# A change to a kernel

A Trainium2 kernel in raw Bass. Each change is traced through the code before it is run; then its result is given, and at the end why.

## The inputs

From the reference program:

~~~python
D_MODEL = 2048
BATCH = 1
SEQ = 256
DEPTH = 2
CHUNK = 64
D_MIX = D_MODEL
N_MIXERS = 4
GROUP_W = D_MIX // N_MIXERS
LRU_HEADS = 4
LRU_BLOCK = GROUP_W // LRU_HEADS
LRU_CONV = 4
LRU_C = 8.0
SCONV_W = 3
GLA_HEADS = 4
GLA_DK = GROUP_W // (2 * GLA_HEADS)
GLA_DV = GROUP_W // GLA_HEADS
GLA_RANK = 16
GLA_TAU = 16.0
ATT_HEADS = 4
ATT_HD = GROUP_W // ATT_HEADS
ATT_PREV_CHUNKS = 8
ATT_BAND = ATT_PREV_CHUNKS + 1
REL_CLIP = 256
N_GROUPS = 4
EXPERTS_PER_GROUP = 4
N_EXPERTS = N_GROUPS * EXPERTS_PER_GROUP
TOP_K = 2
D_EXPERT = D_MODEL // 4
LN_EPS = 1e-5
RMS_EPS = 1e-6
DN_ALPHA = (2 * DEPTH) ** 0.25
DN_BETA = (8 * DEPTH) ** -0.25
IN_SPLITS = (GROUP_W, GROUP_W,
             GROUP_W, GROUP_W, GROUP_W,
             GLA_HEADS * GLA_DK, GLA_HEADS * GLA_DK, GROUP_W, GROUP_W, GLA_RANK,
             GROUP_W, GROUP_W, GROUP_W)
D_IN = sum(IN_SPLITS)
SPLIT_POINTS = tuple(int(p) for p in np.cumsum(IN_SPLITS)[:-1])
~~~

The reference program's inputs, by name, type and shape:

~~~text
x: float32 [1, 256, 2048]
ln0_g: float32 [2048]
ln0_b: float32 [2048]
w_in: float32 [2, 2048, 5648]
conv_a_w: float32 [2, 4, 512]
conv_a_b: float32 [2, 512]
lru_wa: float32 [2, 4, 128, 128]
lru_ba: float32 [2, 512]
lru_wx: float32 [2, 4, 128, 128]
lru_bx: float32 [2, 512]
lru_lam: float32 [2, 512]
conv_b_w: float32 [2, 3, 512]
gla_wa2: float32 [2, 16, 256]
gla_ba2: float32 [2, 256]
gla_norm_w: float32 [2, 512]
att_rel_bias: float32 [2, 4, 513]
w_out: float32 [2, 2048, 2048]
ln1_g: float32 [2, 2048]
ln1_b: float32 [2, 2048]
w_rg: float32 [2, 2048, 4]
b_rg: float32 [2, 4]
w_re: float32 [2, 2048, 16]
b_re: float32 [2, 16]
w_gate: float32 [2, 16, 2048, 512]
w_up: float32 [2, 16, 2048, 512]
w_down: float32 [2, 16, 512, 2048]
ln2_g: float32 [2, 2048]
ln2_b: float32 [2, 2048]
~~~

## The kernel

This version passes the check below. Parts that the changes do not touch are left out, as marked.

~~~python
from contextlib import ExitStack
import itertools
import numpy as np
import concourse.bass as bass
from concourse import mybir
F32 = mybir.dt.float32
F32R = mybir.dt.float32r
I32 = mybir.dt.int32
U32 = mybir.dt.uint32
ALU = mybir.AluOpType
ACT = mybir.ActivationFunctionType
AX = mybir.AxisListType
P = 128
# ... lines 14 to 17 left out
W_IN = [("cqk", 2560), ("ax", 0), ("cv", 3072), ("dq", 4112), ("dk", 4624), ("cg", 3584), ("dv", 5136),
# ... lines 19 to 28 left out
        self.sem, self.per_layer = sem, per_layer
    def at(self, layer, k):
        return layer * self.per_layer + k
def trunk(nc, x, ln0_g, ln0_b, w_in, conv_a_w, conv_a_b, lru_wa, lru_ba, lru_wx, lru_bx, lru_lam, conv_b_w,
          gla_wa2, gla_ba2, gla_norm_w, att_rel_bias, w_out, ln1_g, ln1_b, w_rg, b_rg, w_re, b_re,
          w_gate, w_up, w_down, ln2_g, ln2_b, out):
    _, T, D = x.shape
    L, E = w_gate.shape[0], w_gate.shape[1]
    F = w_gate.shape[3]
    KD = D // P
    KF = F // P
    NT = T // P
    CH = 64
    HEADS = 4
    G = w_rg.shape[2]
    NR = G + E
    NB_MAX = 2 * T // BLK + E
    N_IN = len(W_IN)
    N_OUT = D // 512
    NQ = 4 * (N_IN + N_OUT)
    UNITS = 6
# ... lines 50 to 57 stand in the diff
    LRU_C, TAU = 8.0, 16.0
    ctx = ExitStack()
    with ctx:
        def sb(name, shape, dt=F32):
            return ctx.enter_context(nc.sbuf_tensor(name, shape, dt))
        def semaphore(name):
            return ctx.enter_context(nc.semaphore(name))
        def signal(name, per_layer):
            return Signal(semaphore(name), per_layer)
        h = sb("h", [P, NT, D])
        room_at = (nc.sbuf_base + 31) // 32 * 32
# ... lines 69 to 75 stand in the diff
            return room[:, (96 + kib) * KB:(96 + kib) * KB + words]
        def unit(kib):
            return area(kib, 1024)
        def late(kib, words):
            return room[:, (64 + kib) * KB:(64 + kib) * KB + words]
        def blocks(ap, n):
            return ap.rearrange("p (b t) -> p b t", b=n)
        hT_hi = part("hT_hi", [P, KD, T], arena_at)
        hT_lo = part("hT_lo", [P, KD, T], arena_at + 16 * 1024)
        w_hi = [part(f"w_hi_{i}", [P, 4, 512], at) for i, at in enumerate(
            (arena_at + 32 * 1024, arena_at + 40 * 1024, ring_at + 48 * 1024, ring_at + 56 * 1024))]
        w_lo = [part(f"w_lo_{i}", [P, 4, 512], ring_at + 8 * 1024 * i) for i in range(UNITS)]
        hT = late(0, KD * T).rearrange("p (k t) -> p k t", k=KD)
        r_u, r_r, r_i, r_t = (late(4 * i, 1024) for i in range(4))
        mixT = late(16, KD * T).rearrange("p (k t) -> p k t", k=KD)
        gb_in = late(16, 2 * D).rearrange("p (m n) -> p m n", m=2)
        c_qk, a_qT, b_c = unit(48), unit(48), unit(48)
        c_aT, c_wa2 = area(52, T), area(53, 256)
        c_wca = area(54, KD * 32).rearrange("p (k r) -> p k r", k=KD)
        c_sq, b_p = unit(52), unit(52)
        a_PT = blocks(area(52, HEADS * 384), HEADS)
# ... lines 97 to 99 left out
        r_g, a_H = unit(60), area(62, 1024)
        r_x, a_kT, b_h = unit(66), unit(66), unit(66)
        r_w = area(70, 1024).rearrange("p (m h j) -> p m h j", m=2, h=HEADS)
        r_d = unit(70)
        c_keT = area(74, 512).rearrange("p (t c) -> p t c", t=NT)
        c_scT = blocks(unit(76), 8)
        a_P = blocks(area(74, HEADS * 384), HEADS)
# ... lines 107 to 111 left out
        mix_lo = {k: part(f"mix_lo_{k}", [P, 4, T], arena_at + b * 1024) for k, (_, b) in mix_at.items()}
        gain_1 = area(56, D)
        wr = area(64, KD * 32).rearrange("p (k n) -> p k n", k=KD)
        hT_r = area(48, KD * T).rearrange("p (k t) -> p k t", k=KD)
        wb = area(66, KD * 32).rearrange("p (k n) -> p k n", k=KD)
        wb_sum = area(68, 32)
        lgp = area(82, T)
        h_k = area(66, NT * D).rearrange("p (t k q) -> p t k q", t=NT, k=KD)
        xrow, xe = area(64, 512), area(85, 512)
        y_hi, y_lo = part("y_hi", [P, 512], arena_at + 48 * 1024), part("y_lo", [P, 512], arena_at + 52 * 1024)
        shift_rows = area(54, 512)
        place = part("place", [P, T], arena_at + 50 * 1024)
        marked, weighed = (area(51, 4 * BLK)[:, i * NT * BLK:(i + 1) * NT * BLK].rearrange("p (t s) -> p t s", t=NT)
                           for i in range(2))
        slot_weight = area(51, 4 * BLK + 1)[:, 4 * BLK:4 * BLK + 1]
        wide = area(74, D)
        hmid, sgate, hmT = area(82, P), area(82, 2 * P)[:, P:2 * P], area(87, 2 * P)[:, P:2 * P]
        hot = area(87, NT * BLK).rearrange("p (t s) -> p t s", t=NT)
# ... lines 130 to 136 stand in the diff
        sp = sb("sp", [P, 4, L * 4])
        lnc = sb("lnc", [P, 1 + 2 * L, 2, KD])
        fold = sb("fold", [P, 32])
        below = sb("below", [P, 4, 4])
        iota = sb("iota", [P, BLK])
        limits = sb("limits", [P, T // BLK - 1])
        slot_of = sb("slot_of", [P, 1])
        stats = sb("stats", [P, NT, 4, 6])
        mv = sb("mv", [P, NT, 2])
        rstd = sb("rstd", [P, NT, 2])
        sums, mean_neg, eps_col = sb("sums", [P, NT, 5]), sb("mean_neg", [P, NT]), sb("eps_col", [P, 1])
        nmax, rsum = sb("nmax", [P, 2, HEADS]), sb("rsum", [P, 2, HEADS])
        blast = sb("blast", [P, 8])
        br = sb("br", [P, NR])
        def small(at, shape):
            n = int(np.prod(shape))
            ap = area(83, 512)[:, at:at + n]
            if len(shape) == 2:
# ... lines 155 to 168 left out
        tab = small(426, (3, 16))
# ... lines 170 to 173 left out
        t32 = sb("t32", [P, 2, NT, 16])
        hot_2 = sb("hot_2", [P, 2, NT, BLK])
        over = sb("over", [P, 16, T // BLK - 1])
        carry = sb("carry", [P, 1])
        tabi = sb("tabi", [P, 6, 16], I32)
        first_key = sb("first_key", [P, 16])
        ps = ctx.enter_context(nc.psum_tensor("ps", [P, 8, 512], F32))
# ... lines 181 to 184 left out
        def slot_words(u):
            at = SLOT_KIB[u % SLOTS]
# ... lines 187 to 191 left out
        w_loaded = [semaphore(f"w_loaded_{i}") for i in range(UNITS)]
        w_rounded, w_split, w_used = (signal(n, NQ) for n in ("w_rounded", "w_split", "w_used"))
# ... lines 194 to 196 left out
        mask_ready = signal("mask_ready", 1)
# ... lines 198 to 204 left out
        consts = semaphore("consts")
# ... lines 206 to 215 left out
        z_evac = signal("z_evac", 2 * (N_IN - 1))
        out_first, res_add = signal("out_first", 1), signal("res_add", 2 * N_OUT)
        att_scores, att_max, att_exp, att_prob = (signal(n, 1) for n in ("att_scores", "att_max", "att_exp", "att_prob"))
# ... lines 219 to 230 left out
        mix_rounded, mix_split = signal("mix_rounded", 4), signal("mix_split", 4)
# ... lines 232 to 242 left out
        hot_ready, xrow_done, xrow_ready, xT_done, xe_ready, gu_done, sg_ready, hm_ready, hmT_done, hmT_ready = (
            semaphore(n) for n in ("hot_ready", "xrow_done", "xrow_ready", "xT_done", "xe_ready", "gu_done",
                                   "sg_ready", "hm_ready", "hmT_done", "hmT_ready"))
        y_done, y_ready, place_ready, sc_done, added = (
            semaphore(n) for n in ("y_done", "y_ready", "place_ready", "sc_done", "added"))
        gu_quarter, y_half = [semaphore(f"gu_quarter_{i}") for i in range(3)], semaphore("y_half")
        block = ctx.enter_context(nc.Block())
        def expert_row(eng, row, e):
            lo, hi = {0: (1, T // BLK), 1: (0, 4096), 2: (0, E - 1), 3: (1, 4096), 4: (E, NB_MAX), 5: (E - 1, 4096)}[row]
# ... lines 252 to 259 left out
            for name, ap in (("conv_a_b", conv_a_b), ("lru_ba", lru_ba), ("lru_bx", lru_bx), ("lru_lam", lru_lam),
                             ("gla_ba2", gla_ba2), ("gla_norm_w", gla_norm_w)):
                r0, n = ROWS[name]
                eng.dma_start(par_rows[l * NROWS + r0:l * NROWS + r0 + n, :],
                              ap[l].rearrange("(b c) -> b c", c=P)).then_inc(par_loaded, 16)
        @block.sync
        def _(eng):
            def load_quarter(l, n):
                s, q = n // 4, n % 4
                if s < N_IN:
                    c0 = W_IN[s][1]
                    src = w_in[l, :, c0:c0 + 512].rearrange("(p k) n -> p k n", k=KD)[:, 4 * q:4 * q + 4, :]
                else:
                    c0, k0 = (s - N_IN) * 512, MIX_K[q]
                    src = w_out[l, :, c0:c0 + 512].rearrange("(k p) n -> p k n", p=P)[:, k0:k0 + 4, :]
                if n >= UNITS:
                    eng.wait_ge(w_used.sem, w_used.at(l, n - UNITS + 1))
                eng.dma_start(w_raw(n % UNITS), src).then_inc(w_loaded[n % UNITS], 16)
# ... lines 278 to 290 stand in the diff
                            src = ((ln1_g, ln1_b), (ln2_g, ln2_b))[v % 2][m][v // 2]
                            eng.dma_start(lnc[:, v + 1, m, :], src.rearrange("(p k) -> p k", k=KD)).then_inc(lnc_loaded, 16)
                    for m in range(1, L):
                        load_parameters(eng, m)
                eng.wait_ge(pads_ready, l + 1)
                for c in range(4):
                    eng.dma_start(c_wa2[32 * c:32 * c + RANK, :], gla_wa2[l]).then_inc(small_loaded.sem, 16)
                eng.dma_start(c_wca[:, :, 0:RANK], w_in[l, :, C_A:C_A + RANK].rearrange("(p k) n -> p k n", k=KD)
                              ).then_inc(small_loaded.sem, 16)
                load_vectors(*((ln0_g, ln0_b) if l == 0 else (ln2_g[l - 1], ln2_b[l - 1])))
            expert_regs = {}
            def weights(w, l, e):
                if e < FIXED:
                    return w[l, e]
                return w.rearrange("l e a b -> (l e) a b")[bass.ds(l * E + expert_regs["number"], 1)
                                                           ].rearrange("o a b -> (o a) b")
            def load_unit(l, u):
                e, i = u // PER_E, u % PER_E
                if u == SLOTS:
                    eng.wait_ge(rows_zero.sem, rows_zero.at(l, 1))
                    eng.dma_start(gain_1, ln1_g[l:l + 1].to_broadcast([P, D])).then_inc(gb1_loaded.sem, 16)
                    eng.dma_start(shift_rows[0:P:BLK, :], ln1_b[l].rearrange("(c n) -> c n", c=4)).then_inc(gb1_loaded.sem, 16)
                if e == FIXED and i == 0:
                    eng.wait_ge(tab_ready.sem, tab_ready.at(l, 1))
                if e >= FIXED and i == 0:
                    expert_regs["number"] = expert_row(eng, 2, e)
                if u >= SLOTS:
                    if u == SLOTS:
                        eng.wait_ge(tab_first.sem, tab_first.at(l, 1))
                    if u == SLOTS or (u - SLOTS) % PER_E == 0:
                        expert_regs["last_block"] = expert_row(eng, 3, (u - SLOTS) // PER_E)
# ... lines 322 to 334 stand in the diff
                if i < 4:
                    for m, w in enumerate((w_gate, w_up)):
                        src = weights(w, l, e).rearrange("(p k) n -> p k n", k=KD)
                        eng.dma_start(unit_gu(u)[:, m], src[:, 4 * i:4 * i + 4, :]).then_inc(unit_loaded[u % SLOTS], 16)
                else:
                    src = weights(w_down, l, e).rearrange("(k p) n -> p k n", p=P)
                    for f in range(2):
                        eng.dma_start(unit_down(u)[:, f, :], src[:, 2 * (i - 4) + f, :]
                                      ).then_inc(unit_loaded[u % SLOTS], 16)
            def load_vectors(g, b):
                for m, v in enumerate((g, b)):
                    eng.dma_start(gb_in[:, m, :], v.rearrange("(o n) -> o n", o=1).to_broadcast([P, D])
                                  ).then_inc(gb_in_loaded, 16)
            for t in range(NT):
                for i in range(2):
                    eng.dma_start(h[:, t, 1024 * i:1024 * i + 1024], x[0, t * P:t * P + P, 1024 * i:1024 * i + 1024]
                                  ).then_inc(x_loaded[t][i], 16)
            load_entry(0)
            for l in range(L):
                for m, w in enumerate((lru_wa, lru_wx)):
                    eng.dma_start(r_w[:, m, :, :], w[l].rearrange("h i j -> i h j")).then_inc(lru_loaded.sem, 16)
                for n in range(UNITS, 18):
                    load_quarter(l, n)
                eng.wait_ge(gsc_done.sem, gsc_done.at(l, 1))
                rb = att_rel_bias[l]
                src = bass.AP(tensor=rb.tensor, offset=rb.offset + P + 1,
                              ap=[[1, P], [att_rel_bias.shape[2], HEADS], [1, T]])
                eng.dma_start(blocks(a_H, HEADS), src).then_inc(bias_loaded.sem, 16)
                for n in range(18, 40):
                    load_quarter(l, n)
                    if n in AHEAD_OF:
                        load_unit(l, AHEAD_OF[n])
                eng.wait_ge(att_pT.sem, att_pT.at(l, 1))
                eng.dma_start(wr[:, :, 0:G], w_rg[l].rearrange("(p k) g -> p k g", k=KD)).then_inc(router_loaded.sem, 16)
                eng.dma_start(wr[:, :, G:NR], w_re[l].rearrange("(p k) g -> p k g", k=KD)).then_inc(router_loaded.sem, 16)
                eng.dma_start(br[:, 0:G], b_rg[l:l + 1].to_broadcast([P, G])).then_inc(router_loaded.sem, 16)
                eng.dma_start(br[:, G:NR], b_re[l:l + 1].to_broadcast([P, E])).then_inc(router_loaded.sem, 16)
                for n in range(40, NQ):
# ... lines 373 to 379 stand in the diff
                else:
                    eng.wait_ge(y_done, expert_row(eng, 3, E - 1))
                    load_vectors(ln2_g[l], ln2_b[l])
            eng.wait_ge(h_ready, NT * L + 1)
            eng.dma_start(out[0, 0:P, :], h[:, 0, :]).then_inc(stored, 16)
            for i in range(2):
                sl = slice(i * D // 2, (i + 1) * D // 2)
                eng.wait_ge(h_ready, NT * L + 2 + i)
                eng.dma_start(out[0, P:T, sl], h[:, 1, sl]).then_inc(stored, 16)
            eng.wait_ge(stored, 16 * 3)
        def var_count(n, t):
# ... lines 391 to 397 stand in the diff
            eng.memset(carry[:], 0.0)
# ... lines 399 to 406 stand in the diff
                              pattern=[[1, P]], channel_multiplier=-1)
            eng.iota(iota[:], pattern=[[1, BLK]], base=0, channel_multiplier=0,
                     allow_small_or_imprecise_dtypes=True)
            eng.iota(limits[:], pattern=[[BLK, T // BLK - 1]], base=BLK, channel_multiplier=0,
                     allow_small_or_imprecise_dtypes=True)
            eng.iota(first_key[:], pattern=[[-1, 16]], base=15, channel_multiplier=0,
                     allow_small_or_imprecise_dtypes=True)
            eng.memset(below[:], 1.0)
            eng.drain()
            eng.affine_select(out=below[:], in_=below[:], compare_op=ALU.is_gt, fill=0.0, base=0,
                              pattern=[[1, 4], [-1, 4]], channel_multiplier=0)
            for e in range(FIXED):
                eng.memset(first_key[:, e:e + 1], 1000.0 * (FIXED - e))
            eng.affine_select(out=causal[:, CH:P], in_=causal[:, CH:P], compare_op=ALU.is_ge, fill=0.0, base=-CH,
                              pattern=[[0, CH]], channel_multiplier=1).then_inc(consts, 1)
            def affine(vectors):
                for t in range(NT):
                    eng.tensor_tensor(h[:, t, :], h[:, t, :], vectors[:, 0, :], ALU.mult)
# ... lines 425 to 427 left out
            for l in range(L):
# ... lines 429 to 431 left out
                eng.memset(blocks(a_H, HEADS)[0:CH, :, 0:CH], NEG).then_inc(mask_ready.sem, 1)
                eng.wait_ge(gb_in_loaded, 32 * (l + 1))
                eng.wait_ge(w_used.sem, w_used.at(l, 21))
# ... lines 435 to 440 left out
        def _(eng):
            def round_w(l, n):
                if n >= 4:
                    eng.wait_ge(w_used.sem, w_used.at(l, n - 3))
                eng.wait_ge(w_loaded[n % UNITS], 16 * (l * (NQ // UNITS) + n // UNITS + 1))
                eng.activation(w_hi[n % 4][:], w_raw(n % UNITS), ACT.Copy).then_inc(w_rounded.sem, 1)
# ... lines 447 to 449 left out
            def transposed(n, c, dst):
                eng.wait_ge(xnT_done, n // 2 * 8 + c + 1)
                for k in (2 * c, 2 * c + 1):
                    last = eng.activation(dst[:, k, :], ps[:, c, (k % 2) * T:(k % 2) * T + T], ACT.Identity,
                                          bias=lnc[:, n, 1, k:k + 1], scale=lnc[:, n, 0, k:k + 1])
# ... lines 455 to 488 left out
            for l in range(L):
# ... lines 490 to 492 left out
                def evacuate(s, dst, func=ACT.Copy, scale=1.0):
                    b = 2 * (s % 2)
                    eng.wait_ge(w_used.sem, w_used.at(l, 4 * s + 4))
# ... lines 496 to 504 left out
                eng.activation(c_t1, c_t1, ACT.Exp)
                eng.drain()
                eng.activation(c_t1, c_t1, ACT.Ln, bias=1.0).then_inc(la_ln.sem, 1)
                rounds(9, 10)
                if l == 0:
                    eng.wait_ge(sp_in, 1)
                    eng.activation(sp[:, 1, :], sp[:, 1, :], ACT.Exp).then_inc(sp_exp, 1)
                rounds(10, 11)
                eng.wait_ge(bc_ready.sem, bc_ready.at(l, 1))
                eng.activation(c_qd, c_bcum, ACT.Exp, scale=1.0 / TAU)
                eng.activation(c_ki, c_bcum, ACT.Exp, scale=-1.0 / TAU)
                eng.activation(c_ke, c_t1, ACT.Exp, scale=1.0 / TAU)
                eng.activation(blast[:], c_bcum.rearrange("p (n c) -> p n c", c=CH)[:, :, CH - 1], ACT.Exp,
# ... lines 518 to 527 left out
                for m, (dst, name) in enumerate(((r_r, "lru_ba"), (r_i, "lru_bx"))):
                    for b in range(4):
                        col = ROWS[name][0] + b
                        last = eng.activation(dst[:, b * T:b * T + T], banks(4 + 2 * m, 2)[:, b * T:b * T + T],
                                              ACT.Sigmoid, bias=par[:, l, col:col + 1])
# ... lines 533 to 535 left out
                evacuate(3, a_qT, scale=float(P) ** -0.5)
# ... lines 537 to 543 left out
                for b in range(4):
                    last = eng.activation(r_r[:, b * T:b * T + T], r_r[:, b * T:b * T + T], ACT.Exp,
                                          scale=csn[:, l, b:b + 1])
                last.then_inc(at_ready.sem, 1)
                rounds(21, 24)
                eng.wait_ge(u_ready.sem, u_ready.at(l, 1))
                evacuate(4, a_kT)
                eng.wait_ge(om_ready.sem, om_ready.at(l, 1))
                eng.activation(r_t, r_t, ACT.Sqrt).then_inc(mult_ready.sem, 1)
                rounds(24, 25)
                eng.wait_ge(go_done.sem, go_done.at(l, 1))
                eng.activation(c_sq, banks(4, 2), ACT.Square).then_inc(sq_ready.sem, 1)
                eng.wait_ge(ms_done.sem, ms_done.at(l, 1))
                eng.activation(c_rs, banks(6, 2), ACT.Identity, bias=RMS_EPS, scale=1.0 / P)
                eng.drain()
                eng.activation(c_rs, c_rs, ACT.Sqrt).then_inc(ms_sqrt.sem, 1)
                rounds(25, 28)
                evacuate(5, c_g, ACT.Silu)
# ... lines 562 to 570 stand in the diff
                evacuate(6, a_v)
                rounds(32, 34)
                eng.wait_ge(gla_done.sem, gla_done.at(l, 1))
                eng.wait_ge(att_pT.sem, att_pT.at(l, 1))
                eng.activation(a_PT, ps[:, 4:8, 0:384], ACT.Copy).then_inc(att_pTs.sem, 1)
                rounds(34, 36)
                evacuate(7, r_g, ACT.Gelu_apprx_tanh)
                eng.wait_ge(h_ready, (l + 1) * NT)
                eng.wait_ge(att_o.sem, att_o.at(l, 1))
                eng.activation(mixT[:, 12:16, :].rearrange("p k t -> p (k t)"), banks(4, 2), ACT.Copy
                               ).then_inc(att_done.sem, 1)
                rounds(36, 39)
                def round_mix(k):
                    eng.activation(mix_hi[k][:], mixT[:, k:k + 4, :], ACT.Copy).then_inc(mix_rounded.sem, 1)
                round_mix(8)
                evacuate(8, b_c)
                rounds(39, 41)
                eng.wait_ge(lru_done.sem, lru_done.at(l, 1))
# ... lines 589 to 592 left out
                eng.wait_ge(w_used.sem, w_used.at(l, 4 * N_IN))
# ... lines 594 to 596 left out
                rounds(47, NQ)
# ... lines 598 to 618 left out
                eng.activation(ex, ex, ACT.Exp).then_inc(ex_ready.sem, 1)
# ... lines 620 to 625 left out
                with eng.Fori(0, nb) as j:
                    g = g0 + j
                    eng.wait_ge(gu_done, g + 1)
# ... lines 629 to 640 left out
                for t in range(NT):
# ... lines 642 to 644 left out
                    eng.activation(wide, h[:, t, :], ACT.Square, bias=mean_neg[:, t:t + 1], accum_out=sums[:, t, 4:5])
                    eng.drain()
                    eng.activation(rstd[:, t, 0:1], sums[:, t, 4:5], ACT.Sqrt, bias=eps_col[:], scale=1.0 / D
# ... lines 648 to 653 left out
        def _(eng):
            def turn(n, early):
                def part(c, t):
                    for k in (2 * c, 2 * c + 1):
                        o = (k % 2) * T + t * P
                        last = eng.transpose(ps[:, c, o:o + P], h[:, t, k:D:KD], ident[:])
# ... lines 660 to 668 left out
            def keep_busy(n, bank):
                for _ in range(n):
                    eng.matmul(ps[:, bank, 0:P], ones[:], ident[:], start=True, stop=True)
# ... lines 672 to 678 left out
            for l in range(L):
                def project(s, first, end, between=None):
# ... lines 681 to 683 left out
                    for q in range(first, end):
# ... lines 685 to 687 left out
                        for ks, o in itertools.product(parts, range(2 if name in TOKEN_MAJOR else 4)):
                            if s == 0 and o == 0:
                                eng.wait_ge(hT_split.sem, hT_split.at(l, q + 2 if q else ks[0] // 2 + 1))
                            for k in ks:
                                kk = 4 * q + k
                                hi, lo = w_hi[n % 4][:, k, :], w_lo[n % UNITS][:, k, :]
# ... lines 694 to 704 left out
                        last.then_inc(w_used.sem, 1)
                project(0, 0, 4)
                if l == 0:
                    eng.wait_ge(par_loaded, 16 * 8 * L)
                    eng.transpose(ps[:, 6, 0:L * NROWS], par_rows[0:L * NROWS, :], ident[0:L * NROWS, 0:L * NROWS]
# ... lines 710 to 724 left out
                for b in range(2):
                    for t in range(NT):
                        last = eng.transpose(ps[:, 6, t * 256 + b * P:t * 256 + b * P + P],
                                             c_ke[:, b * T + t * P:b * T + t * P + P], ident[:])
# ... lines 729 to 752 left out
                vv = blocks(c_v, NT)
# ... lines 754 to 762 left out
                def gla_head(hd):
                    b, r0 = hd // 2, (hd % 2) * 64
                    for t in range(NT):
                        c0 = b * T + t * P
                        eng.matmul(ps[:, 4 + hd % 2, c0:c0 + P], vv[:, t, hd * P:hd * P + P],
                                   c_scT[:, (hd % 2) * 4 + b * NT + t, :], start=True, stop=False)
                        for n in (2 * t, 2 * t + 1):
                            if n:
                                o0 = b * T + n * CH
                                last = eng.matmul(ps[:, 4 + hd % 2, o0:o0 + CH], c_state[r0:r0 + 64, n - 1, b, :],
                                                  c_qd[r0:r0 + 64, b * T + n * CH:b * T + n * CH + CH],
                                                  start=False, stop=(n % 2 == 1))
                    return last
                eng.wait_ge(state_ready.sem, state_ready.at(l, 1))
                gla_head(0)
                project(5, 1, 2, {(1, 1): lambda: gla_head(1)})
                gla_head(2)
                project(5, 2, 3, {(2, 1): lambda: gla_head(3).then_inc(go_done.sem, 1)})
                eng.wait_ge(sq_ready.sem, sq_ready.at(l, 1))
                for b in range(2):
                    last = eng.matmul(ps[:, 6 + b, :], ones[:], c_sq[:, b * 512:b * 512 + 512], start=True, stop=True)
# ... lines 784 to 800 stand in the diff
                for hd in range(HEADS):
                    for c in range(3):
                        last = eng.transpose(ps[:, 4 + hd, c * P:c * P + P], a_P[:, hd, c * P:c * P + P], ident[:])
                last.then_inc(att_pT.sem, 1)
                project(8, 0, 2)
                eng.wait_ge(att_pTs.sem, att_pTs.at(l, 1))
                eng.wait_ge(z_evac.sem, z_evac.at(l, 14))
                v = blocks(a_v, NT)
                for hd in range(HEADS):
                    o = ps[:, 4 + hd // 2, (hd % 2) * T:(hd % 2) * T + T]
                    eng.matmul(o, v[:, 0, hd * P:hd * P + P], a_PT[:, hd, 0:T], start=True, stop=False)
                    last = eng.matmul(o[:, P:T], v[:, 1, hd * P:hd * P + P], a_PT[:, hd, T:384], start=False, stop=True)
                last.then_inc(att_o.sem, 1)
                project(8, 2, 4)
                project(9, 0, 4)
                project(10, 0, 4)
                def turn_half(t):
                    eng.wait_ge(xn_ready[t], 2 * l + 2)
                    for b in range(4):
                        for k in range(4):
                            last = eng.transpose(ps[:, 4 - 4 * t + b, k * P:k * P + P], h[:, t, 4 * b + k:D:KD], ident[:])
# ... lines 822 to 834 left out
                for c in range(N_OUT):
                    s = N_IN + c
                    b = 2 * (s % 2)
                    if c == 0:
                        eng.wait_ge(z_evac.sem, z_evac.at(l, 2 * (N_IN - 1)))
                    elif c >= 2:
                        eng.wait_ge(res_add.sem, res_add.at(l, 2 * (c - 2) + 2))
                    def half(q, t):
# ... lines 843 to 845 left out
                        for k in range(4):
                            hi, lo = w_hi[n % 4][:, k, :], w_lo[n % UNITS][:, k, :]
# ... lines 848 to 851 left out
                    if c < N_OUT - 1:
                        for q in range(4):
                            if c == 0:
                                eng.wait_ge(mix_split.sem, mix_split.at(l, q + 1))
                            elif c == 1 and q == 0:
                                eng.wait_ge(mixb_ready.sem, mixb_ready.at(l, 2))
                            half(q, 0)
                            half(q, 1).then_inc(w_used.sem, 1)
                    else:
# ... lines 861 to 863 left out
                        for q in range(4):
                            if q == 3:
                                turn_half(0)
                            half(q, 1).then_inc(w_used.sem, 1)
                    if c == 1:
                        eng.wait_ge(wr_ready.sem, wr_ready.at(l, 1))
                        eng.matmul(ps[:, 7, 0:NR], ones[:], wb_sum[:, 0:NR], start=True, stop=True).then_inc(wb_done.sem, 1)
# ... lines 871 to 876 left out
                eng.matmul(ps[:, 1, 0:32], before[:], M[:, 2], start=True, stop=False)
                eng.matmul(ps[:, 1, 16:32], ones[:], M[:, 2, 0, :], start=False, stop=False)
                eng.matmul(ps[:, 1, 32:48], ones[:], M[:, 2, 0, :], start=False, stop=False)
                eng.matmul(ps[:, 1, 32:48], ones[:], M[:, 2, 1, :], start=False, stop=True).then_inc(ranks_done.sem, 1)
# ... lines 881 to 890 left out
                def turn_rows(ready, count, done):
                    eng.wait_ge(ready, count)
                    for q in range(4):
                        last = eng.transpose(ps[:, 3, q * P:q * P + P], xrow[:, q * P:q * P + P], ident[:])
# ... lines 895 to 909 left out
                def place_block(g):
                    eng.wait_ge(weighed_ready, g + 1)
                    for t in range(NT):
                        for c in range(4):
                            r0 = BLK * c
                            last = eng.matmul(ps[r0:r0 + BLK, 1, P + t * P:P + t * P + P], marked[:, t, :], ident[:],
                                              start=True, stop=True, tile_position=(0, r0))
                    for t in range(NT):
                        for c in range(4):
                            r0 = BLK * c
                            last = eng.matmul(ps[r0:r0 + BLK, 1, P + T:P + T + 1], weighed[:, t, :], ones[:, 0:1],
                                              start=(t == 0), stop=(t == 1), tile_position=(0, r0))
                    last.then_inc(place_done, 1)
                def expert_block(g, first_unit):
                    def loaded(u):
                        per_layer = len(range(u % SLOTS, PER_E * E, SLOTS))
# ... lines 926 to 939 left out
                    last.then_inc(gu_done, 1)
# ... lines 941 to 943 left out
                    eng.transpose(ps[:, 1, 0:P], hmid, ident[:]).then_inc(hmT_done, 1)
                    turn_rows(xrow_ready, g + 1, xT_done)
                    eng.wait_ge(hmT_ready, g + 1)
                    for f in range(KF):
# ... lines 948 to 955 left out
                        if f == 1:
                            last.then_inc(y_half, 1)
# ... lines 958 to 965 left out
                for e in range(E):
                    if e == FIXED:
                        eng.wait_ge(tab_ready.sem, tab_ready.at(l, 1))
                    n, g1 = expert_row(eng, 0, e), expert_row(eng, 1, e)
                    with eng.Fori(0, n) as j:
                        expert_block(g1 + j, PER_E * e)
# ... lines 972 to 985 left out
        def _(eng):
            def tt(o, a, b, op):
                return eng.tensor_tensor(o, a, b, op)
            def ts(o, a, s1, s2, op0, op1=None):
                return eng.tensor_scalar(o, a, s1, s2, op0, op1) if op1 is not None else eng.tensor_scalar(o, a, s1, None, op0)
            def split_w(l, n):
                eng.wait_ge(w_rounded.sem, w_rounded.at(l, n + 1))
                tt(w_lo[n % UNITS][:], w_raw(n % UNITS), w_hi[n % 4][:].bitcast(F32), ALU.subtract
# ... lines 994 to 1071 left out
            eng.tensor_reduce(fold[:], ident[:].rearrange("p (c n) -> p n c", c=4), AX.X, ALU.add).then_inc(fold_ready, 1)
# ... lines 1073 to 1075 left out
            eng.tensor_reduce(slot_of[:], t32[:, 0].rearrange("p t e -> p (t e)"), AX.X, ALU.add)
            for l in range(L):
# ... lines 1078 to 1118 left out
                u, xin = blocks(r_u, 4), blocks(r_x, 4)
# ... lines 1120 to 1173 left out
                splits(25, 26)
                for b in range(4):
                    sl = slice(b * T, b * T + T)
                    eng.tensor_tensor_scan(r_u[:, sl], r_r[:, sl], r_i[:, sl], 0.0, ALU.mult, ALU.add)
                eng.wait_ge(ms_sqrt.sem, ms_sqrt.at(l, 1))
                for i in range(2):
                    eng.reciprocal(c_rs[:, 512 * i:512 * i + 512], c_rs[:, 512 * i:512 * i + 512])
                    splits(26 + i, 27 + i)
                eng.drain()
                tt(c_rs, c_rs, banks(4, 2), ALU.mult).then_inc(rs_done.sem, 1)
                splits(28, 30)
                eng.wait_ge(z_evac.sem, z_evac.at(l, 12))
                eng.wait_ge(rs_done.sem, rs_done.at(l, 1))
                eng.wait_ge(h_ready, (l + 1) * NT)
                for b in range(4):
                    last = eng.scalar_tensor_tensor(mixT[:, 8 + b, :], c_rs[:, bank_order(b) * T:bank_order(b) * T + T],
                                                    column("gla_norm_w", b),
# ... lines 1191 to 1198 stand in the diff
                eng.drain()
                for hd in range(HEADS):
                    ts(a_P[:, hd, 0:P], a_P[:, hd, 0:P], rsum[:, 0, hd:hd + 1], None, ALU.mult)
                    last = ts(a_P[:, hd, P:384], a_P[:, hd, P:384], rsum[:, 1, hd:hd + 1], None, ALU.mult)
                last.then_inc(att_prob.sem, 1)
                splits(32, 37)
                eng.wait_ge(z_evac.sem, z_evac.at(l, 16))
                tt(mixT[:, 0:4, :].rearrange("p k t -> p (k t)"), r_u, r_g, ALU.mult).then_inc(lru_done.sem, 1)
                eng.memset(wr[:, :, NR:32], 0.0)
                def rest_mix(n, k):
                    eng.wait_ge(mix_rounded.sem, mix_rounded.at(l, n))
                    tt(mix_lo[k][:], mixT[:, k:k + 4, :], mix_hi[k][:].bitcast(F32), ALU.subtract
                       ).then_inc(mix_split.sem, 1)
                splits(37, 39)
                rest_mix(1, 8)
                splits(39, 41)
                rest_mix(2, 0)
# ... lines 1216 to 1220 left out
                cv, pp = blocks(b_cv, 4), blocks(b_p, 4)
# ... lines 1222 to 1231 left out
                eng.wait_ge(w_used.sem, w_used.at(l, 4 * N_IN))
# ... lines 1233 to 1238 left out
                def residual(c, t):
                    sl = h[:, t, c * 512:c * 512 + 512]
                    eng.scalar_tensor_tensor(sl, sl, ALPHA, ps[:, 2 * ((N_IN + c) % 2) + t, :], ALU.mult, ALU.add
# ... lines 1242 to 1244 left out
                for c in range(N_OUT - 1):
                    splits(49 + 4 * c, min(51 + 4 * c, NQ))
                    eng.wait_ge(w_used.sem, w_used.at(l, 4 * (N_IN + c) + 4))
                    residual(c, 0)
                    splits(51 + 4 * c, min(52 + 4 * c, NQ))
                    residual(c, 1)
                    splits(52 + 4 * c, min(53 + 4 * c, NQ))
                    if c == 0:
# ... lines 1253 to 1260 left out
                        eng.tensor_reduce(wb_sum, wb.rearrange("p k n -> p n k"), AX.X, ALU.add).then_inc(wr_ready.sem, 1)
                    elif c == 2:
# ... lines 1263 to 1268 left out
                eng.wait_ge(w_used.sem, w_used.at(l, NQ))
# ... lines 1270 to 1294 left out
                eng.tensor_reduce(rank.rearrange("p t r i -> p (t r) i"), above_, AX.X, ALU.add)
# ... lines 1296 to 1303 left out
                eng.tensor_reduce(top_1, lg, AX.X, ALU.max)
# ... lines 1305 to 1307 left out
                eng.drain()
                tt(gap, gap, lg[:, :, 1:5, :], ALU.mult)
                eng.drain()
                eng.tensor_reduce(ex[:, :, 4:5], gap.rearrange("p t g e -> p t (g e)"), AX.X, ALU.add).then_inc(ex_in.sem, 1)
                eng.wait_ge(ranks_done.sem, ranks_done.at(l, 1))
                counts = ps[:, 1, 0:NT * 16].rearrange("p (t e) -> p t e", t=NT)
                tt(hot, iota[:].rearrange("p (o s) -> p o s", o=1).to_broadcast([P, NT, BLK]),
                   counts[:, :, 0:1].to_broadcast([P, NT, BLK]), ALU.is_equal)
                eng.drain()
                tt(hot, hot, M[:, 2, :, 0:1].to_broadcast([P, NT, BLK]), ALU.mult).then_inc(first_hot.sem, 1)
                tt(over[:], ps[:, 1, 32:48].rearrange("p (e o) -> p e o", o=1).to_broadcast([P, 16, T // BLK - 1]),
                   limits[:].rearrange("p (o n) -> p o n", o=1).to_broadcast([P, 16, T // BLK - 1]), ALU.is_gt)
                eng.drain()
                eng.tensor_reduce(tab[:, 0, :], over[:], AX.X, ALU.add)
                eng.drain()
                eng.scalar_tensor_tensor(key, tab[:, 0, :], 16.0, first_key[:], ALU.mult, ALU.add)
                ts(tab[:, 0, :], tab[:, 0, :], 1.0, None, ALU.add)
                eng.drain()
                eng.tensor_reduce(total[:, 0, :], tab[:, 0, :], AX.X, ALU.add)
                eng.tensor_copy(tab[:, 1, 0:1], carry[:])
                tt(tab[:, 1, 1:2], tab[:, 0, 0:1], carry[:], ALU.add)
                eng.drain()
                eng.tensor_copy(tabi[:, 0:2, 0:FIXED], tab[:, 0:2, 0:FIXED])
                tt(tabi[:, 3, 0:FIXED], tab[:, 0, 0:FIXED], tab[:, 1, 0:FIXED], ALU.add)
                eng.tensor_copy(tabi[:, 4, 0:1], total[:, 0, :])
                eng.scalar_tensor_tensor(tabi[:, 5, 0:1], total[:, 0, :], 1.0, carry[:], ALU.subtract, ALU.add
                                         ).then_inc(tab_first.sem, 1)
                tt(sorted_by, key.rearrange("p (o n) -> p o n", o=1).to_broadcast([P, 16, 16]),
                   key.rearrange("p (e o) -> p e o", o=1).to_broadcast([P, 16, 16]), ALU.is_gt)
                eng.drain()
                tt(sorted_blocks, sorted_by, tab[:, 0:1, :].to_broadcast([P, 16, 16]), ALU.mult)
                eng.drain()
                def take_rows(done, count):
                    g_, b_ = (lnc[:, 2 * l + 1, i, :].rearrange("p (c q o) -> p q c o", q=4, o=1).to_broadcast([P, 4, 4, BLK])
                              for i in range(2))
                    x4 = xe.rearrange("p (q c s) -> p q c s", q=4, c=4)
                    eng.wait_ge(done, count)
                    tt(x4, ps[:, 3, :].rearrange("p (q c s) -> p q c s", q=4, c=4), g_, ALU.mult)
                    eng.drain()
                    tt(x4, x4, b_, ALU.add).then_inc(xe_ready, 1)
                take_rows(first_turned.sem, first_turned.at(l, 1))
                eng.tensor_reduce(tab[:, 1, :], sorted_blocks, AX.X, ALU.add)
                eng.drain()
                eng.scalar_tensor_tensor(pos, tab[:, 1:2, :].to_broadcast([P, NT, 16]), float(BLK), counts, ALU.mult, ALU.add)
# ... lines 1352 to 1355 left out
                ts(tab[:, 1, :], tab[:, 1, :], carry[:], None, ALU.add)
                eng.drain()
                eng.tensor_reduce(pos12, t32[:], AX.X, ALU.add)
# ... lines 1359 to 1384 left out
                eng.tensor_reduce(gval, ex[:, :, 0:4], AX.X, ALU.add)
# ... lines 1386 to 1409 left out
                tt(carry[:], carry[:], total[:, 0, :], ALU.add)
                eng.tensor_reduce(expert_at, sorted_by, AX.X, ALU.add)
                eng.tensor_copy(tab[:, 2, :], iota[:, 0:16])
# ... lines 1413 to 1418 left out
                for r0, r1 in ((0, 2), (2, 3)):
                    n = r1 - r0
                    tt(table_by[:, 0:n], tab[:, r0:r1].rearrange("p r (o e) -> p r o e", o=1).to_broadcast([P, n, 16, 16]),
                       sorted_by.rearrange("p (o n) e -> p o n e", o=1).to_broadcast([P, n, 16, 16]), ALU.mult)
                    eng.drain()
                    eng.tensor_reduce(tabf[:, r0:r1], table_by[:, 0:n], AX.X, ALU.add)
                    eng.drain()
                eng.tensor_copy(tabi[:, 0:3, FIXED:], tabf[:, :, FIXED:])
                tt(tabi[:, 3, FIXED:], tabf[:, 0, FIXED:], tabf[:, 1, FIXED:], ALU.add).then_inc(tab_ready.sem, 1)
# ... lines 1428 to 1490 left out
~~~

## The check

Each version is built for the chip and then run in the instruction-level simulator with its race detector on. The run must end, and the outputs must be finite and agree with the reference within bounds. A version can fail by a data race, a semaphore race, a deadlock, NaN or inf, wrong values, a read of memory that it has not written, or a refusal by the build. The simulator fills memory that was never written with NaN and refuses most reads of bytes that still belong to an earlier tile.

## Change 1, to the kernel above

~~~diff
--- before.py
+++ after.py
@@ -50,8 +50,8 @@
     AHEAD = 3
     SLOTS = 10
     PER_E = 6
-    FIXED = 2
-    AHEAD_OF = {24: 0, 44: 1, 54: 2, 57: 3}
+    FIXED = 3
+    AHEAD_OF = {24: 0, 44: 1, 54: 5, 57: 4}
     assert NQ % UNITS == 0 and T == 256 and D == 2048 and F == 512
     ALPHA = float((2 * L) ** 0.25)
     LN_EPS, RMS_EPS = 1e-5, 1e-6
@@ -69,7 +69,7 @@
         room = sb("room", [P, 184 * KB])
         spare = sb("spare", [P, 16 * KB])
         ring_at, arena_at = room_at, room_at + 96 * 1024
-        SLOT_KIB = (None, 64, 80, 112, 0, 16, 128, 32, 48, 96)
+        SLOT_KIB = (None, 64, 16, 0, 112, 80, 128, 32, 48, 96)
         def part(name, shape, at):
             return nc.alloc_sbuf_tensor_at(name, shape, F32R, offset=at)
         def area(kib, words):
@@ -130,7 +130,7 @@
         block_iota = area(87, 3 * BLK)[:, 2 * BLK:3 * BLK]
         place_iota = area(87, 4 * BLK)[:, 3 * BLK:4 * BLK]
         par_rows = area(60, P)
-        ident, ones, before, anti = sb("ident", [P, P]), sb("ones", [P, P]), sb("before", [P, P]), sb("anti", [P, P])
+        ident, ones, before = sb("ident", [P, P]), sb("ones", [P, P]), sb("before", [P, P])
         causal = sb("causal", [P, P])
         par = sb("par", [P, L, NROWS])
         cs, csn = sb("cs", [P, L, 4]), sb("csn", [P, L, 4])
@@ -278,13 +278,11 @@
             def load_entry(l):
                 if l:
                     last_block = expert_row(eng, 3, E - 1)
-                    eng.wait_ge(y_half, last_block)
-                for n in range(2):
+                    eng.wait_ge(gu_done, last_block)
+                for n in range(UNITS):
                     load_quarter(l, n)
                 if l:
                     eng.wait_ge(y_done, last_block)
-                for n in range(2, UNITS):
-                    load_quarter(l, n)
                 if l == 0:
                     for v in range(2 * L):
                         for m in range(2):
@@ -322,13 +320,13 @@
                     eng.wait_ge((*gu_quarter, gu_done, y_half, y_done)[(u - SLOTS) % PER_E], expert_regs["last_block"])
                 elif u == 1:
                     eng.wait_ge(lru_done.sem, lru_done.at(l, 1))
+                elif u == 5:
+                    eng.wait_ge(mix_split.sem, mix_split.at(l, 4))
+                elif u == 4:
+                    eng.wait_ge(w_used.sem, w_used.at(l, 4 * N_IN))
+                elif u == 3:
+                    eng.wait_ge(w_used.sem, w_used.at(l, NQ - 4))
                 elif u == 2:
-                    eng.wait_ge(mix_split.sem, mix_split.at(l, 4))
-                elif u == 3:
-                    eng.wait_ge(w_used.sem, w_used.at(l, 4 * N_IN))
-                elif u == 4:
-                    eng.wait_ge(w_used.sem, w_used.at(l, NQ - 4))
-                elif u == 5:
                     eng.wait_ge(w_used.sem, w_used.at(l, NQ - 2))
                 elif u == 7:
                     eng.wait_ge(w_used.sem, w_used.at(l, NQ))
@@ -373,7 +371,7 @@
                     load_quarter(l, n)
                     if n in AHEAD_OF:
                         load_unit(l, AHEAD_OF[n])
-                for u in range(4, PER_E * E):
+                for u in (3, 2, *range(6, PER_E * E)):
                     load_unit(l, u)
                 if l + 1 < L:
                     load_entry(l + 1)
@@ -391,7 +389,7 @@
             return NT * ((n + 1) // 2) + t + 1
         @block.gpsimd
         def _(eng):
-            for t in (ident, before, anti):
+            for t in (ident, before):
                 eng.memset(t[:], 0.0)
             eng.memset(causal[:], 1.0)
             eng.memset(ones[:], 1.0)
@@ -399,8 +397,6 @@
             eng.drain()
             eng.affine_select(out=ident[:], in_=ident[:], compare_op=ALU.not_equal, fill=1.0, base=0,
                               pattern=[[-1, P]], channel_multiplier=1)
-            eng.affine_select(out=anti[:], in_=anti[:], compare_op=ALU.not_equal, fill=1.0, base=-(P - 1),
-                              pattern=[[1, P]], channel_multiplier=1)
             eng.affine_select(out=before[:], in_=before[:], compare_op=ALU.is_ge, fill=1.0, base=0,
                               pattern=[[-1, P]], channel_multiplier=1)
             eng.affine_select(out=causal[:], in_=causal[:], compare_op=ALU.is_ge, fill=0.0, base=0,
@@ -562,9 +558,9 @@
                 rounds(28, 30)
                 eng.wait_ge(att_max.sem, att_max.at(l, 1))
                 for hd in range(HEADS):
-                    eng.activation(a_P[:, hd, 0:P], ps[:, 4 + hd, 0:P], ACT.Exp, bias=nmax[:, 0, hd:hd + 1],
+                    eng.activation(a_P[:, hd, 0:P], a_P[:, hd, 0:P], ACT.Exp, bias=nmax[:, 0, hd:hd + 1],
                                    accum_out=rsum[:, 0, hd:hd + 1])
-                    last = eng.activation(a_P[:, hd, P:384], ps[:, 4 + hd, P:384], ACT.Exp, bias=nmax[:, 1, hd:hd + 1],
+                    last = eng.activation(a_P[:, hd, P:384], a_P[:, hd, P:384], ACT.Exp, bias=nmax[:, 1, hd:hd + 1],
                                           accum_out=rsum[:, 1, hd:hd + 1])
                 last.then_inc(att_exp.sem, 1)
                 rounds(30, 32)
@@ -784,17 +780,15 @@
                 last.then_inc(ms_done.sem, 1)
                 project(5, 3, 4)
                 project(6, 0, 4)
-                eng.wait_ge(mask_ready.sem, mask_ready.at(l, 1))
                 eng.wait_ge(rs_done.sem, rs_done.at(l, 1))
                 eng.wait_ge(z_evac.sem, z_evac.at(l, 10))
-                qT, kT, band = blocks(a_qT, 4), blocks(a_kT, 4), blocks(a_H, 4)
+                qT, kT = blocks(a_qT, 4), blocks(a_kT, 4)
                 for hd in range(HEADS):
                     for t in range(NT):
                         for sbk in range(t + 1):
                             o = ps[:, 4 + hd, (t + sbk) * P:(t + sbk) * P + P]
-                            eng.matmul(o, qT[:, hd, t * P:t * P + P], kT[:, hd, sbk * P:sbk * P + P], start=True, stop=False)
-                            last = eng.matmul(o, band[:, hd, (t - sbk) * P:(t - sbk) * P + P], anti[:],
-                                              start=False, stop=True)
+                            last = eng.matmul(o, qT[:, hd, t * P:t * P + P], kT[:, hd, sbk * P:sbk * P + P],
+                                              start=True, stop=True)
                 last.then_inc(att_scores.sem, 1)
                 project(7, 0, 4)
                 eng.wait_ge(att_prob.sem, att_prob.at(l, 1))
@@ -1191,8 +1185,13 @@
                                                     c_g[:, b * T:b * T + T], ALU.mult, ALU.mult)
                 last.then_inc(gla_done.sem, 1)
                 eng.wait_ge(att_scores.sem, att_scores.at(l, 1))
-                eng.tensor_reduce(nmax[:, 0, :], ps[:, 4:8, 0:P], AX.X, ALU.max, negate=True)
-                eng.tensor_reduce(nmax[:, 1, :], ps[:, 4:8, P:384], AX.X, ALU.max, negate=True).then_inc(att_max.sem, 1)
+                eng.wait_ge(mask_ready.sem, mask_ready.at(l, 1))
+                band = blocks(a_H, HEADS)
+                tt(a_P[:, :, 0:P], ps[:, 4:8, 0:P], band[:, :, P - 1::-1], ALU.add)
+                tt(a_P[:, :, P:384], ps[:, 4:8, P:384], band[:, :, ::-1], ALU.add)
+                eng.drain()
+                eng.tensor_reduce(nmax[:, 0, :], a_P[:, :, 0:P], AX.X, ALU.max, negate=True)
+                eng.tensor_reduce(nmax[:, 1, :], a_P[:, :, P:384], AX.X, ALU.max, negate=True).then_inc(att_max.sem, 1)
                 splits(30, 32)
                 eng.wait_ge(att_exp.sem, att_exp.at(l, 1))
                 eng.reciprocal(rsum[:], rsum[:])
~~~

### Trace

1. Hunks, in order.
 - Constants: `FIXED` 2→3; `AHEAD_OF` issues units 5 and 4 after quarters 54 and 57.
 - `SLOT_KIB`: slots 2, 3, 4, 5 move to 16, 0, 112, 80.
 - `anti` is dropped from the allocation.
 - `load_entry`: all six quarters wait on `gu_done`; `y_done` comes after them.
 - `load_unit`: waits for units 2 to 5 are permuted.
 - Tail loop: `(3, 2, *range(6, PER_E * E))`.
 - gpsimd: the `anti` memset and select go.
 - ScalarE: Exp reads `a_P` in place instead of PSUM banks 4-7.
 - PE: the band matmul and the `mask_ready` wait go.
 - VectorE: waits `mask_ready`, adds the band reversed into `a_P`, then reduces from `a_P`.

2. Band values. The old second matmul gave out[m,n] = band[127-n, (t-sbk)*128+m]. The bias DMA uses steps `[1, P]` and `[1, T]`, so band[p,c] depends on p+c only, and out[m,n] = band[m, (t-sbk)*128+127-n]. New: `band[:, :, P - 1::-1]` gives column n the value band[m,127-n], matching t=0. For `band[:, :, ::-1]`, j=0 gives 255 and j=127 gives 128 (t=1, sbk=0); j=128 gives 127 and j=255 gives 0 (sbk=1). The masked corner, partitions 0-63 by columns 0-63, gives m<64 and n≥64 both ways. Values agree.

3. Legality of the two adds. There is one PSUM input, `ps[:, 4:8, 0:P]`, and one SBUF input, output in SBUF, shapes [128,4,128] and [128,4,256], all from partition 0. The Trainium skill's PSUM page allows one PSUM tensor input per VectorE instruction. Legal.

4. Does the earlier write of `a_P` (area 74-80 KiB) hit live data? `c_keT` (74-76) and `c_scT` (76-80) lie there. PE reads `c_scT` in `gla_head`, the last before `go_done`; the score matmuls come later on PE and signal `att_scores`, which VectorE awaits. The skill says matmuls complete in program order. For these named tiles, closed.

5. Who overwrites `a_H` (62-66)? `r_g` at 60-64 is written by `evacuate(7, ...)` on ScalarE, after its `att_max` wait; `att_max` is incremented by the last reduce, behind the adds and `eng.drain()`. `wr` (64-66) is loaded after `att_pT`, behind `att_prob`. Banks 4-7 are rewritten by transposes after `att_prob`. Each overwrite is ordered behind the reads. The in-place Exp waits `att_max`.

6. Slots. Unit 5 is at 80 with `mix_split` 4, which unit 2 had there; unit 4 at 112 keeps w_used 4*N_IN; unit 3 at 0 keeps NQ-4; unit 2 at 16 keeps NQ-2. Address and wait moved together. The tail issues 3, 2, 6, ...; with 0, 1, 5, 4 issued earlier, each unit is issued once. Counts on `unit_loaded[u % SLOTS]` are per slot, two DMAs each, and slots 2-5 still see their first unit before u=12..15.

7. `load_entry`. The last expert, 15, has units 90-95, slots 0-5: spare, 64, 16, 0, 112, 80. Units 90-93 are gate/up, so 0-32 KiB is free at `gu_done`; 32-48 is slot 7, last used by unit 87 of expert 14. `w_lo` sits at ring 0-48, and `w_raw` is defined in left-out lines; if it shares those bytes, the earlier load is covered. `gb_in` (80-96) still waits `y_done`.

8. `FIXED` = 3. `first_key` becomes 3000, 2000, 1000 for experts 0-2; other keys are at most 16*7+15 = 127 before the sort offset, so position 2 is expert 2. SP's `e == FIXED and i == 0` wait on `tab_ready` moves to u=18, and PE's to e=3. Expert 2 must therefore be complete in `tabi` at `tab_first`. Is it?

9. The run of lines from the `ranks_done` wait to `tab_first` is printed without a gap. Row 0 is fully written by `eng.tensor_reduce(tab[:, 0, :], over[:], ...)` plus 1. Row 1 gets only `eng.tensor_copy(tab[:, 1, 0:1], carry[:])` and `tt(tab[:, 1, 1:2], tab[:, 0, 0:1], carry[:], ALU.add)`. Then `eng.tensor_copy(tabi[:, 0:2, 0:FIXED], tab[:, 0:2, 0:FIXED])` now covers columns 0, 1, 2. With FIXED = 2 both columns had writers; column 2 of row 1 has none. It should hold carry + n0 + n1. `tabi[:, 3, 2]` is n2 plus the same stale word.

10. Is it mended later? Row 1 of `tab` is recomputed by `eng.tensor_reduce(tab[:, 1, :], sorted_blocks, ...)`, but the later copies into the table are `tabi[:, 0:3, FIXED:]` and `tabi[:, 3, FIXED:]`, columns 3 on. Column 2 of rows 1 and 3 stays stale. No left-out line between the count and `tab_first` can supply it, since the sum needs row 0.

11. What the stale word is. `tab = small(426, (3, 16))`, so element (1,2) is word 426+16+2 = 444 of `area(83, 512)`. That area is shared room; which earlier tile last covered it is in left-out definitions. Earlier mixer temporaries fill the area closely, so a leftover float is likelier than never-written NaN, though neither is shown. A leftover of magnitude near 1 turns into an int of about 0.

12. Follow it with 0 in layer 0, say n0=n1=n2=1. Correct g1 for expert 2 is 2, and last block 3. PE runs `expert_block(g1 + j, ...)` with g=0: waits such as `turn_rows(xrow_ready, g + 1, ...)` and `hmT_ready >= g + 1` need 1, already met by block 0. ScalarE's matching loop can read PSUM while PE writes it for expert 2. SP's `expert_regs["last_block"] = expert_row(eng, 3, 2)` gives 1 instead of 3 for units 22-27, so weights overwrite slots still being read. All are accesses without order. A large leftover would instead hang the waits; NaN would be caught at the read.

13. Weighing. The attention rewrite and slot permutation hold as far as printed. The certain fault is the unwritten prefix for expert 2; its form depends on the leftover. The likeliest is a small number that satisfies waits too early, so the race detector should report unordered accesses first; a read of bad memory, a hang or wrong values are the alternatives.

Verdict before the run: it fails with a data race (chance of passing: 4 in 100).

### Result

The version read memory that it had not written, or went out of bounds.

~~~text
RuntimeError: Attempt to read data for sbuf tensor room (id: 7) accessed memory that's potentially conflicting with
  - mix_lo_8_65 (line 74, 
~~~

## Trying a fix

Step 9 found it. The message refuses a read of `room` bytes last held by `mix_lo_8_65`; its remainder is cut. Likely that tile covers word 444 at 83 KiB, `tab[:, 1, 2]`. The repair writes `carry` plus both earlier counts there, before the existing drain.

~~~diff
--- before.py
+++ after.py
@@ -1326,4 +1326,5 @@
                 eng.tensor_copy(tab[:, 1, 0:1], carry[:])
                 tt(tab[:, 1, 1:2], tab[:, 0, 0:1], carry[:], ALU.add)
+                eng.scalar_tensor_tensor(tab[:, 1, 2:3], tab[:, 0, 0:1], carry[:], tab[:, 0, 1:2], ALU.add, ALU.add)
                 eng.drain()
                 eng.tensor_copy(tabi[:, 0:2, 0:FIXED], tab[:, 0:2, 0:FIXED])
~~~

All three prefix columns have writers before the drain, so rows 1 and 3 of `tabi` get the right start and last block for expert 2. The new operation reads only row 0 and `carry`, both already settled, and needs no space or semaphore. The remaining risk is a second fault hidden by the stop in layer 0: the permuted slots, the later `tab_ready` wait, or the earlier loads in `load_entry`, whose printed waits appear to cover their bytes. Chance of passing: 85 in 100.

The patched version passed the check.

The pass bears out the missing prefix for expert 2, in the simulator only, as the patched version was not run on a chip. The added line cures the fault: it computes the sum and adds no wait. It gives up no part of the change. The forecast's word that the loads in `load_entry` are covered rests partly on left-out lines, `w_raw` among them; the run showed no fault there.

## Why change 1 failed

The rule that decides comes from the check's own text: most reads of bytes that still belong to an earlier tile are refused. Before the change, `FIXED = 2` kept the copy into `tabi` within the two columns of row 1 that had writers.

A chip would be harmed: by the code, rows 1 and 3 of expert 2's table entry would come from whatever word was left there, so its block numbers would be wrong unless that word happened to equal the missing sum.

The trace in hindsight. Steps 9 and 10 found the cause. Step 12 went wrong: "Follow it with 0 in layer 0" carried the stale word on to waits and PSUM, as though the read itself would be let through. Step 13 then ranked unordered accesses first and put "a read of bad memory" among the alternatives.

Step 11 weighed only a leftover float against NaN, and never asked whether the read of an old tile's bytes is itself refused. The printed `tab = small(426, (3, 16))`, `area(83, 512)` and the `mix_lo` tensors placed at `arena_at + b * 1024` show that the word lies in the arena part of `room`, over which other tensors are laid. `mix_at`, which gives `b`, is left out, so the printed lines made the overlap a risk to weigh and did not prove it. The copy precedes every effect of the word's value, so a refused read comes first. The run stopped at that read, so it does not show whether the race of step 12 would have followed.

The patched version does not have the stale prefix.

To carry over. When a constant that bounds a slice grows, list the writer of each newly covered column before the first read. If a column has no writer and lies in memory that an earlier tensor last held, forecast the refused read before any effect of the stale value.
